# A change to a kernel

A Trainium2 kernel in Tile. Each change is traced through the code before it is run; then its result is given, and at the end why.

## The reference

~~~python
import jax, jax.numpy as jnp
from jax import lax
import numpy as np
D_MODEL = 1024
BATCH = 1
SEQ = 1024
DEPTH = 1
DEC_BATCH = 8
DEC_SEQ = 8
PAST_LEN = 8192
PAGE_SIZE = 128
D_MIX = D_MODEL
D_A = D_MIX // 2
A_HEADS = 8
A_HEAD_DIM = D_A // A_HEADS
CHUNK = 128
D_B = D_MIX // 4
CONV_B = 31
D_C = D_MIX - D_A - D_B
CONV_C = 3
D_IN = 2 * D_A + 2 * D_B + 3 * D_C
D_FF = 4 * D_MODEL
EPS = 1e-6
kernel_name = "hybrid_chunkmlp_conformerconv_shortconv_step"
def rmsnorm(x, g):
    xf = x.astype(jnp.float32)
    y = xf * lax.rsqrt(jnp.mean(xf * xf, axis=-1, keepdims=True) + EPS)
    return (y * g.astype(jnp.float32)).astype(x.dtype)
def layernorm(x, g, b):
    xf = x.astype(jnp.float32)
    mu = jnp.mean(xf, axis=-1, keepdims=True)
    var = jnp.mean(jnp.square(xf - mu), axis=-1, keepdims=True)
    y = (xf - mu) * lax.rsqrt(var + EPS)
    return (y * g.astype(jnp.float32) + b.astype(jnp.float32)).astype(x.dtype)
def causal_dwconv(xpad, w):
    return lax.conv_general_dilated(
        xpad, w[:, None, :].astype(xpad.dtype), window_strides=(1,), padding='VALID',
        dimension_numbers=('NWC', 'WIO', 'NWC'), feature_group_count=xpad.shape[-1])
def spatial_prompt(v, ws_tril, bias):
    n, t, _ = v.shape
    vc = v.reshape(n, t // CHUNK, CHUNK, A_HEADS, A_HEAD_DIM)
    mix = jnp.einsum('hts,ncshd->ncthd', ws_tril, vc) + bias.T[None, None, :, :, None]
    return mix.reshape(n, t, D_A)
def spatial_sample(v, ws_tril, bias):
    n, t, _ = v.shape
    p0 = PAST_LEN % CHUNK
    w = ws_tril[:, p0:p0 + t, p0:p0 + t]
    bb = bias[:, p0:p0 + t]
    vh = v.reshape(n, t, A_HEADS, A_HEAD_DIM)
    mix = jnp.einsum('hts,nshd->nthd', w, vh) + bb.T[None, :, :, None]
    return mix.reshape(n, t, D_A)
def mixer_block(h, hist_b, hist_c, spatial_fn, w_in, a_ln_g, a_ln_b, ws_tril, a_bias,
                b_conv_w, b_conv_b, b_ln_g, b_ln_b, c_conv_w, w_out):
    z = h @ w_in
    s = np.cumsum([D_A, D_A, D_B, D_B, D_C, D_C])
    za_u, za_v, zb_a, zb_g, zc_b, zc_c, zc_x = jnp.split(z, list(s), axis=-1)
    u = jax.nn.gelu(za_u)
    v = layernorm(jax.nn.gelu(za_v), a_ln_g, a_ln_b)
    ya = u * spatial_fn(v, ws_tril, a_bias)
    glu = zb_a * jax.nn.sigmoid(zb_g)
    xb = jnp.concatenate([hist_b, glu], axis=1)
    yb = causal_dwconv(xb, b_conv_w) + b_conv_b
    yb = jax.nn.silu(layernorm(yb, b_ln_g, b_ln_b))
    cx = zc_c * zc_x
    xc = jnp.concatenate([hist_c, cx], axis=1)
    yc = zc_b * causal_dwconv(xc, c_conv_w)
    y = jnp.concatenate([ya, yb, yc], axis=-1) @ w_out
    return (y, xb[:, xb.shape[1] - (CONV_B - 1):], xc[:, xc.shape[1] - (CONV_C - 1):], v)
def setup_inputs(seed: int = 0) -> dict:
    key = jax.random.key(seed)
    ks = jax.random.split(key, 24)
    nrm = lambda k, shp, sc: jax.random.normal(k, shp, jnp.float32) * sc
    return {
        "x_prompt": nrm(ks[0], (BATCH, SEQ, D_MODEL), 1.0),
        "x_sample": nrm(ks[1], (DEC_BATCH, DEC_SEQ, D_MODEL), 1.0),
        "state_conv_b": nrm(ks[2], (DEPTH, DEC_BATCH, CONV_B - 1, D_B), 0.5),
        "state_conv_c": nrm(ks[3], (DEPTH, DEC_BATCH, CONV_C - 1, D_C), 0.5),
        "norm1_g": 1.0 + nrm(ks[4], (DEPTH, D_MODEL), 0.02),
        "w_in": nrm(ks[5], (DEPTH, D_MODEL, D_IN), D_MODEL ** -0.5),
        "a_ln_g": 1.0 + nrm(ks[6], (DEPTH, D_A), 0.02),
        "a_ln_b": nrm(ks[7], (DEPTH, D_A), 0.02),
        "a_ws": nrm(ks[8], (DEPTH, A_HEADS, CHUNK, CHUNK), CHUNK ** -0.5),
        "a_bias": 1.0 + nrm(ks[9], (DEPTH, A_HEADS, CHUNK), 0.02),
        "b_conv_w": nrm(ks[10], (DEPTH, CONV_B, D_B), CONV_B ** -0.5),
        "b_conv_b": nrm(ks[11], (DEPTH, D_B), 0.02),
        "b_ln_g": 1.0 + nrm(ks[12], (DEPTH, D_B), 0.02),
        "b_ln_b": nrm(ks[13], (DEPTH, D_B), 0.02),
        "c_conv_w": nrm(ks[14], (DEPTH, CONV_C, D_C), CONV_C ** -0.5),
        "w_out": nrm(ks[15], (DEPTH, D_MIX, D_MODEL), D_MIX ** -0.5),
        "norm2_g": 1.0 + nrm(ks[16], (DEPTH, D_MODEL), 0.02),
        "w_ff1": nrm(ks[17], (DEPTH, D_MODEL, D_FF), D_MODEL ** -0.5),
        "w_ff2": nrm(ks[18], (DEPTH, D_FF, D_MODEL), D_FF ** -0.5),
        "norm_f_g": 1.0 + nrm(ks[19], (D_MODEL,), 0.02),
    }
def reference(x_prompt, x_sample, state_conv_b, state_conv_c, norm1_g, w_in, a_ln_g, a_ln_b,
              a_ws, a_bias, b_conv_w, b_conv_b, b_ln_g, b_ln_b, c_conv_w, w_out, norm2_g,
              w_ff1, w_ff2, norm_f_g):
    xp, xs = x_prompt, x_sample
    cb_p, cc_p, cb_s, cc_s, v_s = [], [], [], [], []
    for l in range(DEPTH):
        ws_tril = jnp.tril(a_ws[l])
        lw = (w_in[l], a_ln_g[l], a_ln_b[l], ws_tril, a_bias[l], b_conv_w[l], b_conv_b[l],
              b_ln_g[l], b_ln_b[l], c_conv_w[l], w_out[l])
        hp = rmsnorm(xp, norm1_g[l])
        zb = jnp.zeros((xp.shape[0], CONV_B - 1, D_B), xp.dtype)
        zc = jnp.zeros((xp.shape[0], CONV_C - 1, D_C), xp.dtype)
        yp, nbp, ncp, _ = mixer_block(hp, zb, zc, spatial_prompt, *lw)
        xp = xp + yp
        hp = rmsnorm(xp, norm2_g[l])
        xp = xp + jnp.square(jax.nn.relu(hp @ w_ff1[l])) @ w_ff2[l]
        hs = rmsnorm(xs, norm1_g[l])
        ys, nbs, ncs, vs = mixer_block(hs, state_conv_b[l], state_conv_c[l], spatial_sample, *lw)
        xs = xs + ys
        hs = rmsnorm(xs, norm2_g[l])
        xs = xs + jnp.square(jax.nn.relu(hs @ w_ff1[l])) @ w_ff2[l]
        cb_p.append(nbp); cc_p.append(ncp); cb_s.append(nbs); cc_s.append(ncs); v_s.append(vs)
    y_prompt = rmsnorm(xp, norm_f_g)
    y_sample = rmsnorm(xs, norm_f_g)
    new_conv_b_prompt = jnp.stack(cb_p)
    new_conv_c_prompt = jnp.stack(cc_p)
    new_conv_b_sample = jnp.stack(cb_s)
    new_conv_c_sample = jnp.stack(cc_s)
    new_chunk_v_sample = jnp.stack(v_s)
    return (y_prompt, y_sample, new_conv_b_prompt, new_conv_c_prompt, new_conv_b_sample, new_conv_c_sample, new_chunk_v_sample)
_first_inputs = setup_inputs
def setup_inputs(seed=0):
    import zlib
    import numpy as np
    out = dict(_first_inputs(seed))
    spreads = {}
    factors = {'a_ln_g': 2.731,
     'a_ln_b': 2.848,
     'a_bias': 7.147,
     'b_conv_b': 5.24,
     'b_ln_g': 8.0,
     'b_ln_b': 8.0,
     'norm2_g': 3.51,
     'norm_f_g': 2.854}
    for name, (base, spread) in spreads.items():
        noise = np.random.default_rng([zlib.crc32(name.encode()), seed]).standard_normal(out[name].shape)
        drawn = base * np.exp(spread * noise) if base else spread * noise
        out[name] = __import__('jax').numpy.asarray(drawn.astype(out[name].dtype))
    for name, factor in factors.items():
        out[name] = (out[name] * factor).astype(out[name].dtype)
    return out
_narrow_inputs = setup_inputs
def setup_inputs(seed=0):
    out = dict(_narrow_inputs(seed))
    wider = {'state_conv_c': 3.03,
     'a_ln_g': 3.07,
     'a_ln_b': 3.07,
     'a_bias': 3.92,
     'b_ln_g': 4.7,
     'b_ln_b': 4.11,
     'norm_f_g': 3.24}
    for name, times in wider.items():
        mean = out[name].mean()
        out[name] = (mean + times * (out[name] - mean)).astype(out[name].dtype)
    return out
_drawn_inputs = setup_inputs
def setup_inputs(seed=0):
    import zlib
    import numpy as np
    out = dict(_drawn_inputs(seed))
    spreads = {}
    factors = {}
    for name, (base, spread) in spreads.items():
        noise = np.random.default_rng([zlib.crc32(name.encode()), seed]).standard_normal(out[name].shape)
        drawn = base * np.exp(spread * noise) if base else spread * noise
        out[name] = __import__('jax').numpy.asarray(drawn.astype(out[name].dtype))
    for name, factor in factors.items():
        out[name] = (out[name] * factor).astype(out[name].dtype)
    return out
~~~

## The kernel

This version passes the check below. Parts that the changes do not touch are left out, as marked.

~~~python
from collections import deque
from contextlib import ExitStack
import concourse.bass as bass
import concourse.tile as tile
from concourse import mybir
from concourse._compat import with_exitstack
F32 = mybir.dt.float32
F32R = mybir.dt.float32r
AF = mybir.ActivationFunctionType
ALU = mybir.AluOpType
AX = mybir.AxisListType
P = 128
NT = 1088
# ... lines 14 to 31 left out
def tile_trunk_step(ctx: ExitStack, tc: tile.TileContext, x, w, par, wst, wss, abias, lng, lnb, stb, stc,
# ... lines 33 to 35 left out
    ring = ctx.enter_context(tc.tile_pool(name="ring", bufs=2))
# ... lines 37 to 41 left out
    act, dve, gp, pe, sp = nc.scalar, nc.vector, nc.gpsimd, nc.tensor, nc.sync
    cnt = [0]
    def nm(s):
        cnt[0] += 1
        return f"{s}_{cnt[0]}"
# ... lines 47 to 60 left out
    def f(ap):
        return ap.bitcast(F32)
# ... lines 63 to 65 left out
    sp.dma_start(out=parT, in_=par)
# ... lines 67 to 74 left out
    def halves(a, hi, lo, lo_eng):
        act.activation(out=hi, in_=a, func=AF.Copy)
        lo_eng.tensor_tensor(out=lo, in0=a, in1=f(hi), op=ALU.subtract)
        return hi, lo
    def mean_rows(col, parts):
        n = parts[0].shape[1]
        st = bank()[:, :n]
        for i, a in enumerate(parts):
            pe.matmul(st, col, a, start=i == 0, stop=i == len(parts) - 1)
        return st
    def rstd_half(col, parts, tok, temp=scratch, how=None):
        n = tok[1]
        st = mean_rows(col, parts)
        sc = temp(F32, n)
        dve.transpose(out=sc, in_=st)
        return (how or rstd_pow)(tok, sc)
    def rstd_newton(tok, sc):
# ... lines 92 to 95 left out
        dve.tensor_scalar(out=m, in0=v[:, 0], scalar1=EPS, scalar2=None, op0=ALU.add)
        act.activation(out=r, in_=m, func=AF.Sqrt)
        dve.reciprocal(out=y0, in_=r)
        dve.tensor_tensor(out=r, in0=y0, in1=y0, op=ALU.mult)
        dve.scalar_tensor_tensor(out=r, in0=r, scalar=-0.5, in1=m, op0=ALU.mult, op1=ALU.mult)
        dve.scalar_tensor_tensor(out=y0, in0=r, scalar=1.5, in1=y0, op0=ALU.add, op1=ALU.mult)
    def rstd_pow(tok, sc):
# ... lines 103 to 105 left out
        gp.tensor_scalar(out=rc, in0=sc[:, :n].rearrange("p (b j) -> p b j", j=32)[:, :, 0],
                         scalar1=EPS, scalar2=None, op0=ALU.add)
# ... lines 108 to 115 left out
    def load(i, tag="raw"):
        raws[i] = ring.tile([P, 1024], F32, tag=tag, name=nm("raw"))
        sp.dma_start(out=raws[i], in_=w[SEQ[i]])
    def split(i, lo_eng, hi_t=None, lo_t=None):
        raw = raws.pop(i)
        hi = ring.tile([P, 1024], F32R, tag="hi", name=nm("whi")) if hi_t is None else hi_t
        lo = ring.tile([P, 1024], F32R, tag="lo", name=nm("wlo")) if lo_t is None else lo_t
        act.activation(out=hi, in_=raw, func=AF.Copy)
        lo_eng.tensor_tensor(out=lo, in0=raw, in1=f(hi), op=ALU.subtract)
        wts[i] = (hi, lo)
# ... lines 126 to 157 left out
    def x_load(c, k0, k1):
        t0, n = CH[c]
        sp.dma_start(out=xraw[c][:, k0:k1, :n], in_=xr_dram[:, k0:k1, t0:t0 + n])
    def x_split(c, k):
        t0, n = CH[c]
        src = xraw[c][:, k, :n]
        act.activation(out=xh[k][:, t0:t0 + n], in_=src, func=AF.Copy, scale=pc(C_G1, k))
        dve.scalar_tensor_tensor(out=xl[k][:, t0:t0 + n], in0=src, scalar=pc(C_G1, k),
                                 in1=f(xh[k][:, t0:t0 + n]), op0=ALU.mult, op1=ALU.subtract)
# ... lines 167 to 169 left out
    def x_sum(c):
        t0, n = CH[c]
        v = xraw[c]
        if c < 2:
            dve.tensor_reduce(out=rb[:, t0:t0 + n], in_=v[:, :, :n].rearrange("p k t -> p t k"), op=ALU.add, axis=AX.X)
            return
        return [lambda a=a, o=o: gp.tensor_tensor(out=o, in0=v[:, 0:a, :n] if a > 1 else v[:, 0, :n],
                                                  in1=v[:, a:2 * a, :n] if a > 1 else v[:, 1, :n], op=ALU.add)
# ... lines 178 to 210 left out
    def v_gelu(i):
# ... lines 212 to 216 left out
        gp.tensor_scalar(out=t[:, 1:2], in0=t[:, 7:8], scalar1=EPS, scalar2=None, op0=ALU.add)
        gp.tensor_tensor(out=t[:, 1:2], in0=t[:, 1:2], in1=pexp[:, 0:1], op=ALU.pow)
        dve.scalar_tensor_tensor(out=vt, in0=vt, scalar=t[:, 6:7], in1=lngT, op0=ALU.subtract, op1=ALU.mult)
    def v_split(i):
        r = i % 2
        vt, t = v32[r], bst[:, r]
        act.activation(out=vh[r], in_=vt, func=AF.Copy, scale=t[:, 1:2])
        dve.scalar_tensor_tensor(out=vl[r], in0=vt, scalar=t[:, 1:2], in1=f(vh[r]), op0=ALU.mult, op1=ALU.subtract)
        if i == 8:
            dve.scalar_tensor_tensor(out=vt[64:128], in0=vt[64:128], scalar=t[64:128, 1:2], in1=lnbT[64:128],
                                     op0=ALU.mult, op1=ALU.add)
            sp.dma_start(out=nvs, in_=vt[64:128, :])
    def v_mix(i):
        r = i % 2
        if i < 8:
            for g in range(2):
# ... lines 233 to 239 left out
                for h in range(2):
                    q = slice(64 * h, 64 * h + 64)
                    dve.tensor_tensor(out=mix[q, 2 * g:2 * g + 2, P * i:P * i + P], in0=pv[q, :, h, :],
                                      in1=abT[q, 2 * g:2 * g + 2, :], op=ALU.add)
        else:
# ... lines 245 to 252 left out
            for j in range(4):
                for h in range(2):
                    q = slice(64 * h, 64 * h + 64)
                    dve.tensor_tensor(out=mv[q, j], in0=pv[q, j, h],
                                      in1=abT[q, j, 0:TS].unsqueeze(1).to_broadcast([64, NSEQ, TS]), op=ALU.add)
# ... lines 258 to 261 left out
    for kp in range(4):
        if kp == 0:
            raws[0] = ring.tile([P, 1024], F32, tag="raw", name="wv0")
            for k in range(2):
                sp.dma_start(out=raws[0][:, 512 * k:512 * k + 512], in_=w[0, :, 512 * k:512 * k + 512])
                x_load(0, k, k + 1)
        else:
            load(kp, "raw" if kp < 2 else "hi")
# ... lines 270 to 273 left out
    sp.dma_start(out=wsr, in_=wst)
    wsr2 = ring.tile([P, 1024], F32, tag="raw", name="wsr2")
    sp.dma_start(out=wsr2[64:128, :512], in_=wss)
    sp.dma_start(out=lngT, in_=lng.partition_broadcast(P))
    raw = raws.pop(0)
    for k in range(2):
        s = slice(512 * k, 512 * k + 512)
        dve.tensor_copy(out=wvh[0][:, s], in_=raw[:, s])
        (dve if k else gp).tensor_tensor(out=wvl[0][:, s], in0=raw[:, s], in1=f(wvh[0][:, s]), op=ALU.subtract)
# ... lines 283 to 317 left out
    for h in range(2):
        sp.dma_start(out=abT[64 * h:64 * h + 64], in_=abias[h].partition_broadcast(64))
    sp.dma_start(out=lnbT[64:128], in_=lnb.partition_broadcast(64))
# ... lines 321 to 326 left out
    act.activation(out=bufV[:, 2048:3072], in_=wsr, func=AF.Copy)
    gp.tensor_tensor(out=bufV[:, 3072:4096], in0=wsr, in1=f(bufV[:, 2048:3072]), op=ALU.subtract)
    act.activation(out=wsS[64:128, 0:512], in_=wsr2[64:128, :512], func=AF.Copy)
# ... lines 330 to 332 left out
    gp.tensor_tensor(out=wsS[64:128, 512:1024], in0=wsr2[64:128, :512], in1=f(wsS[64:128, 0:512]), op=ALU.subtract)
# ... lines 334 to 342 left out
    for m in range(2):
# ... lines 344 to 346 left out
        for j in range(2):
            for h in range(2):
                q = slice(64 * h, 64 * h + 64)
                a = abT[q, 2 * m + j]
                dve.scalar_tensor_tensor(out=a, in0=ps[q, P * (2 * j + h):P * (2 * j + h) + P],
                                         scalar=parT[q, C_AB + 2 * m + j:C_AB + 2 * m + j + 1], in1=a,
                                         op0=ALU.mult, op1=ALU.add)
# ... lines 354 to 399 left out
    def split_far(i):
        raw = raws.pop(i)
        hi = ring.tile([P, 1024], F32R, tag="hi", name=nm("whi"))
        lo = ring.tile([P, 1024], F32R, tag="lo", name=nm("wlo"))
        act.activation(out=lo, in_=raw, func=AF.Copy, scale=-1.0)
        gp.dma_start(out=lo, in_=w[SEQ[i]], accum_op=ALU.add)
        act.activation(out=hi, in_=raw, func=AF.Copy)
        wts[i] = (hi, lo)
# ... lines 408 to 416 left out
    def ahead_of(j):
        if j not in begun:
            begun.add(j)
# ... lines 420 to 468 left out
    def conv31(ft):
# ... lines 470 to 472 left out
        def tap(j):
            w, src, d = pc(C_WB, 31 * ft + j), glu[:, ft, j:j + NPR], dst[:, :NPR]
            if j:
                dve.scalar_tensor_tensor(out=d, in0=src, scalar=w, in1=d, op0=ALU.mult, op1=ALU.add)
            else:
                dve.tensor_scalar(out=d, in0=src, scalar1=w, scalar2=pc(C_CB, ft), op0=ALU.mult, op1=ALU.add)
        def tap_s(j):
            w, src = pc(C_WB, 31 * ft + j), smp[:, :, j:j + TS]
            if j:
                t = stmp[j % 4].rearrange("p (n t) -> p n t", n=NSEQ)
                act.activation(out=t, in_=src, func=AF.Copy, scale=w)
                gp.tensor_tensor(out=sd, in0=sd, in1=t, op=ALU.add)
# ... lines 485 to 489 left out
    def make_glu():
# ... lines 491 to 494 left out
        stmp.extend(gbuf[:, 2 * GW + NT + 64 * i:2 * GW + NT + 64 * i + 64] for i in range(4))
        stbd = stb.rearrange("(f p) n t -> p f n t", p=P)
        for ft in range(2):
            gp.memset(glu[:, ft, 0:NCB], 0.0)
            sp.dma_start(out=glu[:, ft, NCB + NPR:].rearrange("p (n t) -> p n t", n=NSEQ)[:, :, :NCB], in_=stbd[:, ft])
    def g_evac(ft):
        def ev(c, ps, s, n):
            sc = scratch()
            dve.tensor_tensor(out=sc[:, :n], in0=ps, in1=rb[:, s], op=ALU.mult)
            act.activation(out=sc[:, :n], in_=sc[:, :n], func=AF.Sigmoid)
            mid()
            for m, d in g_sl(ft, c):
                dve.tensor_tensor(out=d, in0=shaped(sc[:, m], d), in1=shaped(rb[:, s][:, m], d), op=ALU.mult)
        return ev
    def a_evac(ft):
        def ev(c, ps, s, n):
            for m, d in g_sl(ft, c):
                dve.tensor_tensor(out=d, in0=shaped(ps[:, m], d), in1=d, op=ALU.mult)
# ... lines 513 to 516 left out
    def u_evac(ut):
        def ev(c, ps, s, n):
            sc = scratch()
            dve.tensor_tensor(out=sc[:, :n], in0=ps, in1=rb[:, s], op=ALU.mult)
            act.activation(out=sc[:, :n], in_=sc[:, :n], func=AF.Gelu_apprx_tanh)
            mid()
            dve.tensor_tensor(out=sc[:, :n], in0=sc[:, :n], in1=mix[:, ut, s], op=ALU.mult)
            act.activation(out=ya[0][:, ut, s], in_=sc[:, :n], func=AF.Copy)
# ... lines 525 to 527 left out
            dve.tensor_tensor(out=ya[1][:, ut, s], in0=sc[:, :n], in1=f(ya[0][:, ut, s]), op=ALU.subtract)
# ... lines 529 to 552 left out
    def tails(buf, hist, seq, smp):
        sp.dma_start(out=seq, in_=buf[:, :, NPR:NPR + hist])
        for ft in range(2):
            sp.dma_start(out=smp[:, ft],
# ... lines 557 to 569 left out
    for ft in range(2):
        gp.memset(cx[:, ft, 0:NCC], 0.0)
        sp.dma_start(out=cx[:, ft, NCC + NPR:].rearrange("p (n t) -> p n t", n=NSEQ)[:, :, :NCC], in_=stcd[:, ft])
    yc[0] = [pool.tile([P, NT], F32R, tag=f"yth{2 + i}", name=f"ych{i}") for i in range(2)]
    yc[1] = [pool.tile([P, NT], F32R, tag=f"ytl{2 + i}", name=f"ycl{i}") for i in range(2)]
    def c_evac(ft):
        def ev(c, ps, s, n):
            sc = scratch()
            dve.tensor_tensor(out=sc[:, :n], in0=ps, in1=rb[:, s], op=ALU.mult)
            for m, d in x_sl(cx, ft, c):
                dve.tensor_tensor(out=d, in0=shaped(sc[:, m], d), in1=shaped(rb[:, s][:, m], d), op=ALU.mult)
        return ev
    def cx_evac(ft):
        def ev(c, ps, s, n):
            for m, d in x_sl(cx, ft, c):
                dve.tensor_tensor(out=d, in0=shaped(ps[:, m], d), in1=d, op=ALU.mult)
# ... lines 586 to 590 left out
            for d, src in views:
                act.activation(out=d, in_=src(0), func=AF.Copy, scale=pc(C_WC, 3 * ft))
                mid()
                for j in (1, 2):
                    dve.scalar_tensor_tensor(out=d, in0=src(j), scalar=pc(C_WC, 3 * ft + j), in1=d,
                                             op0=ALU.mult, op1=ALU.add)
        return ev
    def b_evac(ft):
        def ev(c, ps, s, n):
            sc = scratch()
            dve.tensor_tensor(out=c3[0][:, s], in0=c3[0][:, s], in1=rb[:, s], op=ALU.mult)
            dve.tensor_tensor(out=sc[:, :n], in0=ps, in1=c3[0][:, s], op=ALU.mult)
            act.activation(out=yc[0][ft][:, s], in_=sc[:, :n], func=AF.Copy)
            mid()
            dve.tensor_tensor(out=yc[1][ft][:, s], in0=sc[:, :n], in1=f(yc[0][ft][:, s]), op=ALU.subtract)
# ... lines 606 to 608 left out
    def ln_steps(c):
        t0, n = CH[c]
        s = slice(t0, t0 + n)
        def a():
            dve.tensor_tensor(out=lnm[:, :n], in0=accs[0][:, s], in1=accs[1][:, s], op=ALU.add)
        def b():
            st = mean_rows(mean256_f, [lnm[:, :n]])
            q = [lnq[:, :n], scratch(F32, n)]
            for ft in range(2):
                dve.tensor_tensor(out=accs[ft][:, s], in0=accs[ft][:, s], in1=st, op=ALU.subtract)
                act.activation(out=q[ft], in_=accs[ft][:, s], func=AF.Square)
            dve.tensor_tensor(out=q[0], in0=q[0], in1=q[1], op=ALU.add)
        def d():
            rstd_half(mean256_f, [lnq[:, :n]], CH[c])
        def e():
            bc = scratch()
            rstd_bcast(CH[c], bc[:, :n])
            for ft in range(2):
                dve.tensor_tensor(out=accs[ft][:, s], in0=accs[ft][:, s], in1=bc[:, :n], op=ALU.mult)
                act.activation(out=accs[ft][:, s], in_=accs[ft][:, s], func=AF.Silu, scale=pc(C_LG, ft),
                               bias=pc(C_LB, ft))
        def g():
            for ft in range(2):
                act.activation(out=yb[0][ft][:, s], in_=accs[ft][:, s], func=AF.Copy)
                dve.tensor_tensor(out=yb[1][ft][:, s], in0=accs[ft][:, s], in1=f(yb[0][ft][:, s]), op=ALU.subtract)
# ... lines 634 to 641 left out
    for ft in range(2):
        if ft:
            pop(len(bg) + 1)
            credit[0] = 0.0
            bg.extend([lambda: None] * PAD + [ln_slot] * 10)
# ... lines 647 to 655 left out
    rb2 = pool.tile([P, NT], F32, tag="rb", name="rb2")
    first.close()
    lo_of[0] = dve
    pairs.append(ctx.enter_context(tc.tile_pool(name="pairs", bufs=1, space=bass.MemoryType.PSUM)))
# ... lines 660 to 664 left out
    def x2_fill(i, g):
        for k in range(4):
            a = (4 * i + k) * P
            sp.dma_start(out=x2[i][:, k, gs(g)], in_=x[a:a + P, gs(g)])
    def gs(g):
        return slice(G2 * g, G2 * g + G2)
    def both(ps, gr=(0, 1)):
        return ps.rearrange("p (g t) -> p g t", g=2)[:, gr[0]:gr[-1] + 1, :H]
    def halfs(a, gr=(0, 1)):
        return a.rearrange("p (g t) -> p g t", g=2)[:, gr[0]:gr[-1] + 1]
    OC = ((0, 288), (288, 256))
    def out_part(ps, wt, g, ks, first, last, cs=(0, 1)):
        for c in cs:
            o, n = OC[c]
# ... lines 679 to 681 left out
    def out_evac(fo, g, ps, first, cut=(0, G2)):
# ... lines 683 to 685 left out
        dve.tensor_tensor(out=xx, in0=ps[:, 224 + o:224 + o + n], in1=xx, op=ALU.add)
        sc = rb2[:, s] if first else (vv[0][:, G2 + o:G2 + o + n] if g else rb2[:, G2 + o:G2 + o + n])
        act.activation(out=sc, in_=xx, func=AF.Square)
        sp.dma_start(out=x2d[fo, :, s], in_=xx)
        if first:
            return lambda: None
        return lambda: dve.tensor_tensor(out=rb2[:, s], in0=rb2[:, s], in1=sc, op=ALU.add)
    npart = {}
    def norm_half(g, cut=(0, G2)):
        s = slice(G2 * g + cut[0], G2 * g + cut[0] + cut[1])
        npart[g, cut] = halves(rb2[:, s], ya[0][:, 0, s], ya[0][:, 1, s], dve)
    def stat_mm(parts, ps, cut, col=mean1k):
        for o, n in OC:
            if cut[0] <= o < cut[0] + cut[1]:
                for i, a in enumerate(parts):
                    pe.matmul(ps[:, 224 + o:224 + o + n], col, a[:, o - cut[0]:o - cut[0] + n],
                              start=i == 0, stop=i == len(parts) - 1)
    def stat_rest(g, ps, buf, cut):
        o, n = cut
        sc = buf[:, G2 * g + o:G2 * g + o + n]
        dve.transpose(out=sc, in_=ps[:, 224 + o:224 + o + n])
        rstd_newton((G2 * g + o, n), sc)
        rstd_bcast((G2 * g + o, n), sc)
    def norm_stat(g, ps, buf, cut=(0, G2)):
        stat_mm(npart[g, cut], ps, cut)
        stat_rest(g, ps, buf, cut)
    xops = [[], []]
    def xop(g, s):
        return xops[g][s]
# ... lines 715 to 718 left out
    def quart(a):
        return a.rearrange("p (k t) -> p k t", k=4)
    def xq(g, kh, th):
        t0 = G2 * g + H * th
        return x2[kh][:, :, t0:t0 + H]
    def x_norm(g, ks, c):
        a = slice(G2 * g + OC[c][0], G2 * g + OC[c][0] + OC[c][1])
        for k in ks:
            xx = x2[k // 4][:, k % 4, a]
            dve.scalar_tensor_tensor(out=xx, in0=xx, scalar=pc(C_G2, k), in1=rb2[:, a], op0=ALU.mult, op1=ALU.mult)
    XAT = [(0, 0), (1, 0), (1, 1), (0, 0), (0, 1), (1, 1), (1, 0)]
    def x_hi(g, s):
        act.activation(out=quart(xop(g, s)[0]), in_=xq(g, *XAT[s]), func=AF.Copy)
    def x_lo(g, s):
        hi, lo = xop(g, s)
        dve.tensor_tensor(out=quart(lo), in0=xq(g, *XAT[s]), in1=quart(f(hi)), op=ALU.subtract)
    def x_comb(g, out, a, b):
        dve.tensor_tensor(out=xq(g, *out), in0=xq(g, *a), in1=xq(g, *b), op=ALU.subtract)
    def x_ops(g):
        return [lambda: (x_norm(g, range(4), 0), x_hi(g, 0)),
                lambda: x_norm(g, range(4, 8), 0),
                lambda: (x_hi(g, 1), x_lo(g, 0)),
                lambda: x_norm(g, range(4), 1),
                lambda: x_lo(g, 1),
                lambda: (x_comb(g, (0, 0), (0, 1), (0, 0)), x_hi(g, 3)),
                lambda: (x_norm(g, range(4, 8), 1), x_hi(g, 5)),
                lambda: x_lo(g, 3),
                lambda: x_comb(g, (0, 1), (1, 1), (0, 1)),
                lambda: x_lo(g, 5),
                lambda: (x_comb(g, (1, 1), (1, 1), (0, 0)), x_hi(g, 2), x_hi(g, 4)),
                lambda: x_lo(g, 2),
# ... lines 750 to 755 stand in the diff
    wod = dram.tile([6, 2, P, 1024], F32, tag="wod", name="wod")
    wob = {}
    def out_keep(fo, wt):
        wob[fo] = wt
        for i in range(2):
            if fo < 6:
                sp.dma_start(out=wod[fo, i], in_=f(wt[i]))
    def out_fetch(fo, tags=None):
        wob[fo] = [ring.tile([P, 1024], F32R, tag=t, name=nm("wob")) for t in tags] if tags else wo2
        for i in range(2):
            sp.dma_start(out=f(wob[fo][i]), in_=wod[fo, i])
    w1d = dram.tile([7, P, 1024], F32, tag="w1d", name="w1d")
    w1raw = [pool.tile([P, NT], F32, tag=f"a{m}0", name=f"w1raw{m}")[:, :1024] for m in "hl"]
    w1tmp = pool.tile([P, NT], F32, tag="ah1", name="w1tmp")[:, :512]
    w1op = [pool.tile([P, NT], F32R, tag=t, name=f"w1op_{t}")[:, :1024] for t in ("al1", "ah2", "al2", "ah3", "al3", "ah4", "al4")]
    def w_load(j, raws_):
        for i in range(2):
            sp.dma_start(out=raws_[i], in_=w[26 + 2 * j + i])
    def w_sums(s, raws_, s2):
        a11, a12, a21, a22 = raws_[0][:, :512], raws_[0][:, 512:], raws_[1][:, :512], raws_[1][:, 512:]
        if s == 2:
            dve.tensor_tensor(out=a21, in0=a11, in1=a21, op=ALU.subtract)
            dve.tensor_tensor(out=s2, in0=a22, in1=a21, op=ALU.subtract)
        if s == 3:
            dve.tensor_tensor(out=a11, in0=s2, in1=a11, op=ALU.add)
            dve.tensor_tensor(out=a12, in0=a12, in1=s2, op=ALU.subtract)
    def w_parts(s, raws_, s2, op):
        a11, a12, a21, a22 = raws_[0][:, :512], raws_[0][:, 512:], raws_[1][:, :512], raws_[1][:, 512:]
        hi, lo = op[:, :512], op[:, 512:]
        src = [a11, a12, s2, a11, a21, a12, a22][s]
        act.activation(out=hi, in_=src, func=AF.Copy)
        dve.tensor_tensor(out=lo, in0=src, in1=f(hi), op=ALU.subtract)
# ... lines 788 to 790 left out
    def w1_prep(s):
        w_prep(s, w1raw, w1tmp, w1op[s])
        sp.dma_start(out=w1d[s], in_=f(w1op[s]))
    at_bank.extend((0, 3, 0))
# ... lines 795 to 833 left out
    for fo, extra in zip(range(3, KT), ((), (0, 1), (2,), (3, 4), (5, 6))):
        job(out_job(fo, extra))
    vv.append(pool.tile([P, NT], F32, tag="v", name="vv"))
    todo = deque()
    xops[0] += [tuple(pool.tile([P, NT], F32R, tag=f"a{m}{i}", name=f"xa{m}{i}") for m in "hl") for i in range(7)]
    todo.extend(x_ops(0))
    def some(n):
        for _ in range(n):
            if todo:
                todo.popleft()()
    gd = [dram.tile([7, P, G2], F32, tag=f"gd{p}", name=f"gd{p}") for p in range(16)]
    grd = [dram.tile([7, 2, P, G2], F32, tag=f"gr{p}", name=f"gr{p}") for p in range(16)]
    SPLIT = (0, 3, 4, 5)
    wraw = [None, None]
    wslot = list(wo2)
    stemp = [None]
    UNITS = 32
    def unit_load(u):
        w_load(u, wraw[u % 2])
    def wop(u, s):
        v = wslot[s] if u < UNITS - 1 else last_slot(s)
# ... lines 855 to 864 stand in the diff
    def stage_slot(u, key):
        n = stn[0 if u else 1]
        stn[0 if u else 1] += 1
        i = n % 15 if u else n // 2
        for h in (0, 1) if u else (n % 2,):
            assert owner.get((i, h), "") in done, (key, owner[i, h])
# ... lines 871 to 876 stand in the diff
    def ps_of(u, name):
        if (u, name) not in banks:
# ... lines 879 to 893 stand in the diff
                    opens and k == 0, k == 3, not opens)
    def ff1_out(u, s, gr):
        ps = both(ps_of(u, chain(u, s, gr)[0]), gr)
        def slot(name, last=False):
            key = (u, name) if u else (u, name, gr[0])
            if key not in stg:
                stg[key] = stage_slot(u, key)
            if last:
                done.add(key)
            t = stg[key]
            return (t, halfs(t, gr)) if u else (t, t.rearrange("p (g t) -> p g t", g=1))
        def spill(name, d, last=False):
            t = slot(name, last)[0]
            sp.dma_start(out=d[:, H * gr[0]:H * gr[-1] + H], in_=t[:, H * gr[0]:H * gr[-1] + H] if u else t)
        def copy(name, func=AF.Copy):
            act.activation(out=slot(name)[1], in_=ps, func=func)
        def square(name, add, last=True):
            c = slot(name)[1]
            dve.tensor_tensor(out=c, in0=c if u == 0 else ps, in1=slot(add, last)[1], op=ALU.add)
            dve.scalar_tensor_tensor(out=c, in0=c, scalar=0.0, in1=c, op0=ALU.max, op1=ALU.mult)
        def part_hi(name, i):
            act.activation(out=slot(name + "h")[1].bitcast(F32R), in_=slot(name)[1], func=AF.Copy)
            spill(name + "h", grd[u][i, 0])
        def part_lo(name, i):
            c = slot(name)[1]
            dve.tensor_tensor(out=c.bitcast(F32R), in0=c, in1=slot(name + "h", True)[1], op=ALU.subtract)
            spill(name, grd[u][i, 1], True)
        def sub(out, a, b):
            dve.tensor_tensor(out=slot(out)[1], in0=slot(a)[1], in1=slot(b)[1], op=ALU.subtract)
        def combine():
            sub("t1", "g12", "g11")
            part_hi("t1", 3)
            sub("g12", "g22", "g12")
# ... lines 927 to 951 stand in the diff
        elif s == 1:
            square("g11", "p0")
            part_hi("g11", 0)
        elif s == 2:
            copy("u2")
        elif s == 3:
            copy("p3")
        elif s == 4:
            square("g22", "p3")
            part_hi("g22", 5)
        elif s == 5:
            square("g12", "u2", False)
            combine()
        else:
            copy("g21", AF.Relu)
            fourth()
            los[0]()
            at(now[0] + 1, lambda: (los[1](), los[2]()))
            at(now[0] + 2, los[3])
    later = deque()
    GS = []
    def g_slots():
        GS.extend(xops[1][:2])
        for i in range(2, 7):
            GS.extend((xops[0][i], xops[1][i]))
# ... lines 977 to 980 left out
    def g_load(b, s):
        hi, lo = gop(b, s)
        for i in range(2):
            t = slice(G2 * i, G2 * i + G2)
            if s in SPLIT:
                sp.dma_start(out=f(hi)[:, t], in_=grd[2 * b + i][s, 0])
                sp.dma_start(out=f(lo)[:, t], in_=grd[2 * b + i][s, 1])
            else:
                sp.dma_start(out=f(lo)[:, t], in_=gd[2 * b + i][s])
    def g_split(b, s):
        if s not in SPLIT:
            hi, lo = gop(b, s)
            act.activation(out=hi, in_=f(lo), func=AF.Copy)
            dve.tensor_tensor(out=lo, in0=f(lo), in1=f(hi), op=ALU.subtract)
    acc0 = []
    def acc_new():
        acc0.extend(pool.tile([P, NT], F32, tag=t, name=f"acc_{t}") for t in ("ah0", "al0", "ah1", "al1"))
# ... lines 998 to 1002 left out
        if key not in banks:
            i = q if g0 and name == "b" else (2 * (u % 2) + TAGS[name] + q) % 4
            banks[key] = pair(i), i
        return banks[key][0]
    def ff2_mm(u, s, q, gr):
        b = (u - 16) // 2
        hi, lo = wop(u, s)
        gh, gl = gop(b, s)
        ps = ps2(u, q, CHAIN[s], gr[0] if len(gr) == 1 else 0)
        for g in gr:
            for i in range(2):
                c, t = slice(128 * (2 * i + q), 128 * (2 * i + q) + 128), slice(G2 * i + H * g, G2 * i + H * g + H)
                mm3(ps[:, 512 * g:512 * g + H], (hi[:, c], lo[:, c]), (gh[:, t], gl[:, t]), OPENS[s] and i == 0, i == 1, not OPENS[s])
    TO = [(0, 0), (0, 0), (0, 1), (1, 1), (1, 1), (0, 1), (1, 0)]
    NEW = [True, False, True, True, False, False, True]
    def ff2_out(u, s, q, gr):
        i, th = TO[s]
        ps = both(ps2(u, q, CHAIN[s], gr[0] if len(gr) == 1 else 0), gr)
        a = acc(2 * (u % 2) + q + 4 * i).rearrange("p (g h t) -> p h g t", g=2, h=2)[:, th, gr[0]:gr[-1] + 1]
        if u < 18 and NEW[s]:
# ... lines 1023 to 1035 stand in the diff
    def at(i, job_):
        beside.setdefault(i, []).append(job_)
    LEAD = 6
    when = {}
    for u in range(UNITS):
        for s in range(7):
            if u == 0:
                i = -1
            elif u < UNITS - 1:
                i = max(last_use[u - 1, s] + 1, first_use[u, s] - LEAD, when[u - 1, 6])
            else:
                i = max(last_use[UNITS - 3, (2, 2, 3, 3, 4, 4, 5)[s]] + 1, first_use[u, 0] + (-10, -9, -8, -4, -3, -2, -1)[s])
            when[u, s] = max(i, when.get((u, s - 1), -1))
            if u == 1:
                at(last_use[0, s] + 1, lambda s=s: sp.dma_start(out=f(wslot[s]), in_=w1d[s]))
            elif u == UNITS - 1 and s == 3:
                at(when[u, s] - 1, lambda u=u, s=s: w_sums(s, wraw[u % 2], stemp[0]))
                at(when[u, s], lambda u=u, s=s: w_parts(s, wraw[u % 2], stemp[0], last_slot(s)))
            elif u:
                at(when[u, s], lambda u=u, s=s: prep(u, s))
    free = [0, 1, 2, 2, 3, 3, 4]
# ... lines 1057 to 1065 left out
    for i in range(4):
        for u, fos in ((17, (0, 1, 4, 5)), (18, (2, 3, 6, 7))):
            at(first_use[u + 2 * i, 0] + 1, lambda fo=fos[i]: gp.dma_start(out=acc(fo), in_=x2d[fo], accum_op=ALU.add))
    fin = [None]
    tmps = [0]
    def tmp():
        tmps[0] += 1
        return x2_slot(tmps[0] % 8)
# ... lines 1074 to 1081 left out
    def fin_add(g, fo, sc, cut=(0, G2)):
        s = slice(G2 * g + cut[0], G2 * g + cut[0] + cut[1])
        if fo != sum_from(cut):
            dve.tensor_tensor(out=fin[0][:, s], in0=fin[0][:, s], in1=sc, op=ALU.add)
    def fin_scale(g, fo, cut=(0, G2)):
        xx = acc(fo)[:, G2 * g + cut[0]:G2 * g + cut[0] + cut[1]]
        act.activation(out=xx, in_=xx, func=AF.Copy, scale=pc(C_GF, fo))
    def fin_half(g, cut=(0, G2)):
        s = slice(G2 * g + cut[0], G2 * g + cut[0] + cut[1])
        npart[g, cut] = halves(fin[0][:, s], *(v[:, s] for v in GS[0]), dve)
    def fin_out(g, fo, eng, q, cut=(0, G2)):
        s = slice(G2 * g + cut[0], G2 * g + cut[0] + cut[1])
        xx = acc(fo)[:, s]
        eng.tensor_tensor(out=xx, in0=xx, in1=fin[0][:, s], op=ALU.mult)
        q.dma_start(out=y_dram[:, fo, s], in_=xx)
    after = {}
    def then(i, job_):
        after.setdefault(i, []).append(job_)
    def fin_sqs(i, g, fos, cut=(0, G2), half=None):
# ... lines 1101 to 1106 left out
        at(i, lambda: scs.extend(fin_sq(g, fo, cut) for fo in fos))
        at(i, lambda: [fin_scale(g, fo, cut) for fo in fos])
        then(i, sums)
    E = [first_use[UNITS - 1, 6] + 1, len(steps)]
# ... lines 1111 to 1115 left out
    at(E[0] + 2, lambda: norm_stat(0, pair(banks[UNITS - 2, 0, "c", 1][1]), fin[0]))
    for fo in range(8):
        at(E[0] + 4 + fo, lambda fo=fo: fin_out(0, fo, gp, sp))
# ... lines 1119 to 1127 left out
    def early():
# ... lines 1129 to 1135 left out
        def outs():
            rstd_bcast(t, sc)
            for i, fo in enumerate((2, 0, 1, 4, 3, 6, 5, 7)):
                fin_out(1, fo, gp if i % 2 == 0 or i > 5 else dve, sp, CUT[0])
# ... lines 1140 to 1146 left out
    def run(i):
        u, s, gr = steps[i]
        now[0] = i
        if u < 16:
            ff1_mm(u, s, gr)
        else:
            for q in range(2):
                ff2_mm(u, s, q, gr)
        for job_ in beside.pop(i, []):
            job_()
        if u < 16:
            ff1_out(u, s, gr)
        else:
            for q in range(2):
                ff2_out(u, s, q, gr)
        for job_ in after.pop(i, []):
            job_()
    def raw_first():
        wraw[0] = [ring.tile([P, 1024], F32, tag="raw", name=f"wraw{i}") for i in range(2)]
        unit_load(0)
    def slot_ring():
        wslot.append(ring.tile([P, 1024], F32R, tag="hi", name=nm("wsh")))
        wslot.append(ring.tile([P, 1024], F32R, tag="lo", name=nm("wsl")))
    rest = [lambda: out_fetch(1, ("hi", "lo")), lambda: out_fetch(2, ("hi", "lo")), raw_first,
            lambda: out_fetch(4, ("hi", "lo")), lambda: out_fetch(5, ("hi", "lo")), lambda: None, slot_ring]
    stemp[0] = vv[0][:, 0:512]
    norm_half(0)
    for i, fo in enumerate((6, 7, 0, 1, 2, 3, 4)):
        ps = new_pair()
        out_part(ps, wob[fo], 1, range(KT), True, True)
        if i == 0:
            norm_stat(0, new_pair(), rb2)
        if i == 6:
            some(len(todo))
            prep(0, 0)
            prep(0, 1)
            w_sums(2, wraw[0], stemp[0])
            w_sums(3, wraw[0], stemp[0])
        out_evac(fo, 1, ps, i == 0)()
        rest[i]()
        some(3)
    ps, st = [pair(2), pair(1)], pair(3)
    out_part(ps[0], wob[5], 1, range(KT), True, True, (0,))
    for s in (2, 3):
        w_parts(s, wraw[0], stemp[0], wslot[s])
    out_evac(5, 1, ps[0], False, OC[0])()
    norm_half(1, OC[0])
    out_part(ps[1], wob[5], 1, range(KT), True, True, (1,))
    stat_mm(npart[1, OC[0]], st, OC[0])
    add = out_evac(5, 1, ps[1], False, OC[1])
    stat_rest(1, st, rb2, OC[0])
    add()
    norm_half(1, OC[1])
    slot_ring()
    wslot.append(pool.tile([P, NT], F32R, tag="v", name="wsv")[:, :1024])
# ... lines 1202 to 1229 stand in the diff
    for fo in (6, 7, 2, 3):
        sq = last_sq[fo] if fo in last_sq else fin_sq(1, fo, TH[1])
        stat_tok(ps, [sq], mean1k_f, 16, False, fo == 3)
    stat_chain(1, ps, CUT[1])
    for fo in (2, 3):
        fin_scale(1, fo, TH[1])
    for i, fo in enumerate((0, 1, 4, 5, 6, 7, 2, 3)):
        fin_out(1, fo, dve, act if i % 2 else sp, CUT[1])
_OUTS = [("y", (1024, NT)), ("nbp", (256, 30)), ("ncp", (256, 2)), ("nbs", (256, 8, 30)), ("ncs", (256, 8, 2)),
         ("nvs", (64, 512))]
def _layout(i):
    import numpy as np
    c = np.ascontiguousarray
    x = np.concatenate([i["x_prompt"].reshape(1024, 1024), i["x_sample"].reshape(64, 1024)], 0)
    w_in = i["w_in"][0]
    def cols(m):
        k, n = m.shape
        t = m.reshape(8, 128, n // 128, 128)
        return [t[:, :, j].transpose(1, 0, 2).reshape(128, 1024) for j in range(n // 128)]
    ws = []
    wv = w_in[:, 512:1024].reshape(4, 2, 128, 512)
    ws += [wv[j].transpose(1, 0, 2).reshape(128, 1024) for j in range(4)]
    u, a, g = cols(w_in[:, :512]), cols(w_in[:, 1024:1280]), cols(w_in[:, 1280:1536])
    b, cc, xx = cols(w_in[:, 1536:1792]), cols(w_in[:, 1792:2048]), cols(w_in[:, 2048:2304])
    ws += [g[0], a[0], g[1], a[1]] + u + [cc[0], xx[0], b[0], cc[1], xx[1], b[1]]
    ws += cols(i["w_out"][0])
    f1 = cols(i["w_ff1"][0])
    for j in range(16):
        ws += f1[2 * j:2 * j + 2]
    w2 = i["w_ff2"][0].reshape(8, 2, 2, 128, 2, 2, 2, 128)
    for b in range(8):
        for h in range(2):
            ws += [w2[b, :, :, :, o, h].transpose(2, 1, 0, 3, 4).reshape(128, 1024) for o in range(2)]
# ... lines 1263 to 1273 left out
    return {
        "x": c(x.T), "w": c(np.stack(ws)), "par": c(np.concatenate(par, 1)),
# ... lines 1276 to 1285 left out
def kernel(**inputs):
# ... lines 1287 to 1291 left out
    for name, a in _layout({k: np.asarray(v) for k, v in inputs.items()}).items():
        arrays[f"in_{name}"] = a
        args.append(nc.dram_tensor(f"in_{name}", a.shape, mybir.dt.from_np(a.dtype), kind="ExternalInput").ap())
    for name, shape in _OUTS:
        args.append(nc.dram_tensor(f"out_{name}", shape, F32, kind="ExternalOutput").ap())
# ... lines 1297 to 1299 left out
    return _unlayout({name: r.results[0][f"out_{name}"] for name, _ in _OUTS})
~~~

## The check

Each version is built for the chip and then run in the instruction-level simulator with its race detector on. The run must end, and the outputs must be finite and agree with the reference within bounds. A version can fail by a data race, a semaphore race, a deadlock, NaN or inf, wrong values, a read of memory that it has not written, or a refusal by the build. The simulator fills memory that was never written with NaN and refuses most reads of bytes that still belong to an earlier tile. Tile gives a tile its slot at its first write; tiles of one tag take their slots in the order in which the code first writes them, while other ready work may be reordered; a deadlock over slots is found when the kernel is built. The race detector takes semaphore waits and drains, with what follows from them, as order. Queue order serves between TensorE's matmuls and transposes, except in the row-tile case below; on another engine it does not order a compute instruction's write after an earlier compute instruction's read, whatever the distance. It also counts as data races, when nothing orders them, two engines on one PSUM bank and 32-partition quadrant, reads included; two matmuls from different row tiles of one tiling mode into one bank and quadrant; and two Pool instructions in which different Q7 cores both read or both write the same 16 partitions, the cores being counted from each operand's start partition. A wait on an engine's compute instruction covers its earlier compute instructions. Most reads of SBUF or PSUM bytes last written under another tensor's name are refused, padding included.

## Change 1, to the kernel above

~~~diff
--- before.py
+++ after.py
@@ -750,6 +750,11 @@
                 lambda: (x_comb(g, (1, 0), (1, 0), (1, 1)), x_hi(g, 6)),
                 lambda: x_lo(g, 4),
                 lambda: x_lo(g, 6)]
+    def hi_of(g, at_, slot):
+        act.activation(out=quart(xop(g, slot)[0]), in_=xq(g, *at_), func=AF.Copy)
+    def lo_of_(g, at_, slot):
+        hi, lo = xop(g, slot)
+        dve.tensor_tensor(out=quart(lo), in0=xq(g, *at_), in1=quart(f(hi)), op=ALU.subtract)
     x2_load("cm")
     held = []
     vv = []
@@ -855,10 +860,10 @@
         return v[:, :512], v[:, 512:]
     def prep(u, s):
         w_prep(s, wraw[u % 2], stemp[0], wslot[s] if u < UNITS - 1 else last_slot(s))
-        if s == 6 and u + 2 < UNITS:
+        if s == 6 and 0 < u and u + 2 < UNITS:
             unit_load(u + 2)
     ST = [0, 2, 4, 6, 8, 10, 12, 14, 1, 3, 5, 9, 11, 13, 15]
-    stn = [13, 0]
+    stn = [12, 0]
     owner = {}
     def x2_slot(i):
         return x2[i // 8].rearrange("p k t -> p (k t)")[:, G2 * (i % 8):G2 * (i % 8) + G2]
@@ -871,6 +876,9 @@
             owner[i, h] = key
         t = x2_slot(ST[i])
         return t if u else t[:, H * (n % 2):H * (n % 2) + H]
+    PLAIN = 10
+    PL = [(0, 0, "c", True), (1, 1, "c", False), (2, 0, "d", True), (6, 1, "d", False),
+          (0, 6, "b", True), (2, 6, "a", True), (1, 5, "b", False), (6, 5, "a", False)]
     done = {""}
     banks = {}
     stg = {}
@@ -879,15 +887,16 @@
             banks[u, name] = pair(3 * u + "abcd".index(name))
         return banks[u, name]
     def chain(u, s, gr):
-        return ("d", True) if (u, s, gr) == (0, 5, (1,)) else (CHAIN[s], OPENS[s])
+        return PL[s - PLAIN][2:] if s >= PLAIN else (CHAIN[s], OPENS[s])
     CHAIN = ["a", "c", "a", "b", "a", "b", "a"]
     OPENS = [True, True, False, True, False, False, False]
     def ff1_mm(u, s, gr):
-        hi, lo = wop(u, s)
         name, opens = chain(u, s, gr)
+        ws, xs_ = PL[s - PLAIN][:2] if s >= PLAIN else (s, s)
+        hi, lo = wop(u, ws)
         ps = ps_of(u, name)
         for g in gr:
-            xh_, xl_ = xop(g, s)
+            xh_, xl_ = xop(g, xs_)
             for k in range(4):
                 c, t = slice(128 * k, 128 * k + 128), slice(H * k, H * k + H)
                 mm3(ps[:, 512 * g:512 * g + H], (hi[:, c], lo[:, c]), (xh_[:, t], xl_[:, t]),
@@ -927,25 +936,29 @@
             part_hi("g12", 4)
             sub("t2", "g22", "t1")
             spill("t2", gd[u][2])
+        def own_square(name):
+            c = slot(name)[1]
+            dve.tensor_tensor(out=c, in0=c, in1=c, op=ALU.mult)
         def fourth():
-            c = slot("g21")[1]
-            dve.tensor_tensor(out=c, in0=c, in1=c, op=ALU.mult)
+            own_square("g21")
             spill("g21", gd[u][1])
-            t4 = "u2" if u else "p5"
+            t4 = "u2" if u else ("t4" if gr[0] else "p5")
             sub(t4, "g21", "t2")
             spill(t4, gd[u][6], True)
             slot("g21", True)
             slot("t2", True)
-        def twelve():
-            if gr[0]:
-                c = slot("p5")[1]
-                dve.tensor_tensor(out=c, in0=c, in1=slot("p3")[1], op=ALU.add)
-            square("g12", "p5", False)
         los = [lambda: part_lo("g11", 0), lambda: part_lo("g22", 5), lambda: part_lo("t1", 3), lambda: part_lo("g12", 4)]
-        if u == 0:
+        if s >= PLAIN:
+            name = {1: "g11", 3: "g21", 6: "g12", 7: "g22"}.get(s - PLAIN)
+            if name:
+                copy(name, AF.Relu)
+            if name == "g22":
+                later.extend([lambda: (own_square("g11"), part_hi("g11", 0)), lambda: own_square("g12"),
+                              lambda: (own_square("g22"), part_hi("g22", 5)), combine, fourth] + los)
+        elif u == 0:
             copy({0: "p0", 1: "g11", 3: "p3", 5: "p5", 2: "g12", 4: "g22", 6: "g21"}[s], AF.Relu if s == 6 else AF.Copy)
             if s == 6:
-                later.extend([lambda: (square("g11", "p0"), part_hi("g11", 0)), twelve,
+                later.extend([lambda: (square("g11", "p0"), part_hi("g11", 0)), lambda: square("g12", "p5", False),
                               lambda: (square("g22", "p3"), part_hi("g22", 5)), combine, fourth] + los)
         elif s == 0:
             copy("p0")
@@ -1023,13 +1036,14 @@
             act.activation(out=a, in_=ps, func=AF.Copy)
         else:
             dve.tensor_tensor(out=a, in0=ps, in1=a, op=ALU.add)
-    steps = [(0, s, (0,)) for s in range(7)] + [(0, s, (1,)) for s in (0, 1, 3, 5, 2, 4, 6)]
+    steps = [(0, s, (0,)) for s in range(7)] + [(0, PLAIN + j, (1,)) for j in range(8)]
     steps += [(u, s, (0, 1)) for u in range(1, UNITS - 2) for s in range(7)]
     steps += [(u, s, (0,)) for u in (UNITS - 2, UNITS - 1) for s in range(7)]
     steps += [(u, s, (1,)) for u in (UNITS - 2, UNITS - 1) for s in (0, 1, 2, 4, 6)]
     steps += [(u, s, (1,)) for u in (UNITS - 2, UNITS - 1) for s in (3, 5)]
     first_use, last_use = {}, {}
     for i, (u, s, gr) in enumerate(steps):
+        s = PL[s - PLAIN][0] if s >= PLAIN else s
         first_use.setdefault((u, s), i)
         last_use[u, s] = i
     beside = {}
@@ -1202,28 +1216,46 @@
     y_slots()
     wraw[1] = [pool.tile([P, NT], F32, tag=f"yt{m}3", name=f"wrawo{m}")[:, :1024] for m in "hl"]
     g_slots()
-    todo.extend(x_ops(1))
     prep(0, 4)
+    B11, B21, B12, B22 = (0, 0), (1, 0), (0, 1), (1, 1)
+    a21 = wraw[0][1][:, :512]
+    sp.dma_start(out=a21, in_=w[27, :, 0:512])
+    def a21_parts():
+        hi, lo = wslot[2][:, :512], wslot[2][:, 512:]
+        act.activation(out=hi, in_=a21, func=AF.Copy)
+        dve.tensor_tensor(out=lo, in0=a21, in1=f(hi), op=ALU.subtract)
+        unit_load(2)
+    def stat_last():
+        stat_rest(1, st, rb2, OC[1])
+        stemp[0] = x2_slot(7)[:, :512]
+        unit_load(3)
+    beside_b = {
+        0: lambda: (prep(0, 5), prep(0, 6), stat_mm(npart[1, OC[1]], st, OC[1])),
+        1: lambda: x_norm(1, range(4), 0),
+        2: lambda: (hi_of(1, B11, 0), x_norm(1, range(4, 8), 0)),
+        3: lambda: (hi_of(1, B21, 1), lo_of_(1, B11, 0)),
+        4: lambda: lo_of_(1, B21, 1),
+        5: stat_last,
+        6: lambda: (x_norm(1, range(4), 1), a21_parts()),
+        7: lambda: (hi_of(1, B12, 6), lo_of_(1, B12, 6)),
+        8: lambda: x_norm(1, range(4, 8), 1),
+        9: lambda: (hi_of(1, B22, 5), lo_of_(1, B22, 5)),
+        10: lambda: (x_comb(1, B11, B12, B11), hi_of(1, B11, 3)),
+        11: lambda: (x_comb(1, B12, B22, B12), hi_of(1, B12, 4), lo_of_(1, B11, 3)),
+        12: lambda: (x_comb(1, B22, B22, B11), hi_of(1, B22, 2)),
+        13: lambda: lo_of_(1, B22, 2),
+        14: lambda: (x_comb(1, B21, B21, B22), hi_of(1, B21, 6), lo_of_(1, B12, 4), lo_of_(1, B21, 6)),
+    }
     for i in range(len(steps)):
-        for _ in range({14: 5, 15: 4, 16: 3, 17: 3, 18: 3}.get(i, 0)):
+        for _ in range({16: 5, 17: 4, 18: 3, 19: 3, 20: 3}.get(i, 0)):
             later.popleft()()
         if i == first_use[16, 0]:
             acc_new()
         if i == first_use[UNITS - 2, 0]:
             fin[0] = pool.tile([P, NT], F32, tag="rb", name="fin")
         run(i)
-        if i == 0:
-            prep(0, 5)
-        elif i == 1:
-            some(1)
-            prep(0, 6)
-            some(1)
-            stat_mm(npart[1, OC[1]], st, OC[1])
-            stat_rest(1, st, rb2, OC[1])
-            stemp[0] = x2_slot(7)[:, :512]
-            unit_load(3)
-        else:
-            some(2)
+        if i in beside_b:
+            beside_b[i]()
     ps = pair(3)
     o = G2 + CUT[1][0]
     stat_tok(ps, [fin[0][:, o:o + 288]], mean1k_f, last=False)
~~~

### Trace

1. Hunks in order.
 - Helpers `hi_of` and `lo_of_`: ACT and DVE writes to `xop(g, slot)` from an `x2` quarter.
 - `prep` no longer loads unit 2 at `u == 0`; `stn` goes from 13 to 12 (first ring slot for u >= 1).
 - `PL` is new: (weight slot, x slot, chain, opens).
 - `chain` and `ff1_mm` use `PL` for s >= 10.
 - `ff1_out`: new `own_square`, `twelve` removed, `t4` gets its own slot for group 1, new branch for plain products.
 - `steps`: group 1 of unit 0 has 8 plain steps; `first_use` and `last_use` are mapped to weight slots.
 - Main loop: reload of `a21`, `beside_b` instead of `some`, pops moved to 16..20.

2. Do the eight products give the right blocks? `w_parts` uses `[a11, a12, s2, a11, a21, a12, a22]`. Slots 0 and 1 are filled by `prep(0, 0)` and `prep(0, 1)` before `w_sums(2)` and `w_sums(3)` change a11 and a12, so they hold raw a11 and a12. `w_sums` never writes a22, so slot 6 is raw. Slot 2 is refilled with a21. With x slots 0=B11, 1=B21, 6=B12, 5=B22: chain c is a11·B11+a12·B21 (g11), d is a21·B11+a22·B21 (g21), b is a11·B12+a12·B22 (g12), a is a21·B12+a22·B22 (g22). Copies at j=1,3,6,7 carry those names. Each is Relu, then squared by `own_square`, or in `fourth` for g21. The algebra is right.

3. Is a21 really raw? `w_sums(2)` overwrote it with a11-a21. `sp.dma_start(out=a21, in_=w[27, :, 0:512])` reloads it; `w_load(0)` puts w[27] in `raws_[1]`, so this is the same block. It follows `prep(0, 4)`, the last reader of the modified a21, and same-tile accesses are ordered by Tile. `prep(0, 6)` reads only columns 512 on, at step 0. `a21_parts` runs after step 6, writes `wslot[2]` (read at step 2, next at step 9), then loads unit 2 over `wraw[0]`. `prep(2, 0)` falls at 16. `w_prep`'s body is left out.

4. Step numbers: unit 0 is 0..6 and 7..14; unit 1 is 15..21. Weight uses: slot 0 at 7 and 11, slot 1 at 8 and 13, slot 2 at 9 and 12, slot 6 at 10 and 14, slots 3, 4, 5 last at 3, 4, 5. Unit 1 loads come at `last_use[0, s] + 1`: 12, 14, 13, 4, 5, 6, 15. Each is issued after the last matmul on that slot, and slot 6 is first needed at 21. They close.

5. Are the x operands ready and still valid? `beside_b[i]` runs after `run(i)`. xop 0: hi at 2, lo at 3; xop 1: hi at 3, lo at 4; first uses at 7 and 8. xop 6 (B12): at 7, used at 11 and 12. xop 5 (B22): at 9, used at 13 and 14. B12 spans tokens 272..543 and so needs both OC pieces: c0 was scaled at 1, c1 at 6. B22 has c0 at 2 and c1 at 8. The c1 scale needs `stat_rest(1, st, rb2, OC[1])`, done at 5.

6. Combinations: at 10 B11 becomes B12-B11, slot 3; at 11 B12 becomes B22-B12, slot 4; at 12 B22 becomes B22-(B12-B11), slot 2; at 14 B21 becomes B21 minus that, slot 6. This matches `x_ops` and `XAT`. Does each lo read the same value as its hi? Slot 0's lo at 3 precedes 10; slot 1's at 4 precedes 14; slot 5's at 9 precedes 12; slot 6's at 7 precedes 11; slot 3's at 11, slot 2's at 13, slot 4's at 14, with no later rewrite. Slot 6 is rewritten at 14, after its matmuls at 12. Unit 1 reads it at 21.

7. PSUM. `st` is `pair(3)`, now read at step 5 instead of 1. Chain d also takes pair index 3, but first at step 9, and group 0 uses only a, b, c. Group 1 writes `ps[:, 512:...]`, the second bank of each pair, and each chain opens once (7, 9, 11, 12). The Trainium skill's PSUM page says `first_mm` clears bits for one bank across the written quadrants, so group 0's bank and the other chains keep theirs. j=0 stops and j=1 adds without start, the bits still set, so the sum is kept. Unit 1 takes 3 (a), 5 (c), 4 (b); if `pair`, left out, works modulo 4, these reuse d, b, a, copied out at 10, 13, 14. No cycle is seen.

8. Staging count. `stn[1]` serves unit 0. Group 0 needs p0,g11,g12,p3,g22,p5,g21 (n 0..6); group 1 then takes g11,g21,g12,g22 (7..10). Pops add g11h,g22h,t1,t1h,g12h,t2 (11..16), then g11h,g22h,t1,t1h,g12h,t2,t4 (17..23). That is 24 keys, indices 0..11, so a start of 12 for unit 1 agrees.

9. Do staging writes hit live x data? `ST[0..7]` are even slots, group 0's x, finished at `some(len(todo))`. Up to step 14 n reaches only 10, index 5. Odd slots hold group 1's x: the first is slot 1 at n=16, popped at 16, and unit 1's p0 goes to slot 11 at step 15. Both follow the last x reads at 14. Slot 7 becomes `stemp` at 5 while still holding B11/B12 data for k=3; is it written early? Unit 1 uses the `w1d` DMAs, so the first write is `w_sums` for `prep(2, 2)` at 18. It closes.

10. Does `assert owner... in done` hold with pops 5,4,3,3,3 at 16..20? Unit 1: p0 n=12, g11 13, g11h 14 are fresh. Step 17: u2 takes index 0 (group 0's p0, g11); nine pops have finished group 0. Step 18: p3 takes index 1, group 0's. Step 19: g22 index 2, group 0; g22h index 3, g21 of group 0 and g11 of group 1. The latter is done by `los[0]`, pop 15, and 5+4+3+3=15 happen before run 19. It holds exactly. Step 20: g12 index 4 needs group 1's g21 (pop 14) and g12 (pop 18); all 18 are done. t1, t1h, g12h, t2 take 5..8, all done. Step 21 and unit 2 take 9..11, including t4, closed by `spill(t4, ..., True)`. Later units keep the 13-in-15 pattern.

11. Other moves. `stat_mm` for OC[1] at step 0 reads `ya[0]` before any `xops[1]` write at 2, so any sharing in the unprinted `y_slots` is harmless there. `prep(0, 6)` writes `wsv`, tag "v", after the last real read of `vv`, in `w_parts(2)`; passing `stemp[0]` on only slices it. `unit_load(3)` at 5 precedes unit 3. The body of `rstd_bcast` is left out; it ran with chains a and c open before and does so here with b open too, which leaves a small unknown.

12. New operands: ACT and DVE touch SBUF or PSUM, copies into F32R follow the existing form, and no Pool or DMA access to PSUM is added. No new tile is allocated, so space is unchanged.

13. No fault was found. The riskiest new accesses are the stage slots over group 1's x and the tight step 19 assert; the first is closed by n=10 at step 14, the second by pop 15, `los[0]`. The forecast is a pass, with the unprinted helpers as the residue.

Verdict before the run: it passes the check (chance of passing: 86 in 100).

### Result

The version passed the check.

## Why change 1 passed

A near version gave wrong values:

~~~text
output 0 (1, 1024, 1024): relative error 2.525e-01 (under 2e-2 is asked for); farthest at (0, 792, 971): -4.575096607208252 for 2.967775821685791
output 1 (8, 8, 1024): relative error 1.609e-06 (under 2e-2 is asked for); farthest at (1, 5, 267): 7.011784553527832 for 7.0118088722229
output 2 (1, 1, 30, 256): relative error 6.716e-07 (under 2e-2 is asked for); farthest at (0, 0, 16, 129): -1.5212597846984863 for -1.5212570428848267
output 3 (1, 1, 2, 256): relative error 8.227e-07 (under 2e-2 is asked for); farthest at (0, 0, 1, 84): -3.2463865280151367 for -3.246381998062134
[cut]
~~~

From that version to this one:

~~~diff
--- before.py
+++ after.py
@@ -1245,6 +1245,5 @@
         12: lambda: (x_comb(1, B22, B22, B11), hi_of(1, B22, 2)),
         13: lambda: lo_of_(1, B22, 2),
-        14: lambda: (lo_of_(1, B12, 4), x_comb(1, B21, B21, B22)),
-        15: lambda: (hi_of(1, B21, 6), lo_of_(1, B21, 6)),
+        14: lambda: (x_comb(1, B21, B21, B22), hi_of(1, B21, 6), lo_of_(1, B12, 4), lo_of_(1, B21, 6)),
     }
     for i in range(len(steps)):
~~~

The place most easily broken is the last use of group 1's `B21` as x data. Unit 1 starts at step 15, and its `copy("p0")` takes staging number 12: `stn = [12, 0]`, and `ST[12]` is 11. `x2_slot(11)` is `x2[1]`, k = 1, tokens 544 to 1087. That covers the k = 1 part of `B21 = (1, 0)`, tokens 544 to 815.

`run(i)` comes before `beside_b[i]()`, so anything in entry 15 reads `x2` after p0 has been written there. The passing entry 14 holds `x_comb(1, B21, B21, B22), hi_of(1, B21, 6)` and `lo_of_(1, B21, 6)`, all issued before step 15. Tile orders the later p0 write after those reads.

The near version combined at 14 but split at 15, so hi and lo of x slot 6 took unit 1's product for k = 1. Tile orders that read behind the p0 write, which gives finite wrong values, not a race. Slot 6 feeds product 6 of units 1 to 15, the g21 part. The message fits: only the prompt output fails among those printed, farthest at token 792, inside 544 to 815. The sample rows, 1024 on, are right. The message names no buffer; the rule comes from the code's order and slot arithmetic.

On a chip. No chip run of this version is shown, and a pass in the simulator leaves that open.

The trace in hindsight. Step 9 decided it: p0 in slot 11 at step 15, "Both follow the last x reads at 14". The near run confirms how narrow that margin is.

Step 11 has two false statements. "the last real read of `vv`, in `w_parts(2)`" is wrong: the later `add()` from `out_evac(5, 1, ps[1], False, OC[1])` reads `sc` in `vv[0]`; it still precedes `prep(0, 6)`. "with chains a and c open before and does so here with b open too" is wrong: c ends at s = 1 and b at s = 5, each copied inside `run`, so only a awaits another product.

The pass settles the doubt over `rstd_bcast` for the simulator. Steps 3, 7 and 11 touched the unprinted `w_prep`, `pair` and `y_slots`.

To carry over. When operand preparation is spread over steps and its source buffer is recycled for staging, compute the first staging slot of the next unit and check that every read of those bytes is issued before that unit's first output copy, counting work placed after `run(i)` as later than it.
